# A change to a kernel

A Trainium2 kernel in raw Bass. Each change is traced through the code before it is run; then its result is given, and at the end why.

## The inputs

From the reference program:

~~~python
D_MODEL = 1024
BATCH = 1
SEQ = 256
DEPTH = 4
CHUNK = 64
N_MIXERS = 3
EPS = 1e-6
D_FF = 4 * D_MODEL
MEM_LEN = 256
X_HEADS = 4
X_HEAD_DIM = 256
X_WIDTH = X_HEADS * X_HEAD_DIM
SSM_D_INNER = 2 * D_MODEL
SSM_HEAD_DIM = 64
SSM_HEADS = SSM_D_INNER // SSM_HEAD_DIM
SSM_GROUPS = 8
SSM_HPG = SSM_HEADS // SSM_GROUPS
SSM_STATE = 128
SSM_CONV = 4
SSM_BC = SSM_GROUPS * SSM_STATE
SSM_CONV_DIM = SSM_D_INNER + 2 * SSM_BC
SSM_IN = SSM_D_INNER + SSM_CONV_DIM + SSM_HEADS + X_WIDTH
DIFF_HEADS = 8
DIFF_HEAD_DIM = 64
DIFF_V_DIM = 2 * DIFF_HEAD_DIM
DIFF_QK = DIFF_HEADS * 2 * DIFF_HEAD_DIM
DIFF_WIDTH = DIFF_HEADS * DIFF_V_DIM
DIFF_IN = 2 * DIFF_QK + DIFF_WIDTH + X_WIDTH
Q_BLOCK = 128
SGU_BLOCK = 128
SGU_GROUPS = 8
SGU_WIDTH = D_MODEL
SGU_GROUP_DIM = SGU_WIDTH // SGU_GROUPS
SGU_IN = 2 * SGU_WIDTH + X_WIDTH
N_SSM = (DEPTH + 2) // 3
N_DIFF = (DEPTH + 1) // 3
N_SGU = DEPTH // 3
kernel_name = 'hybrid_streaming_encoder_trunk'
~~~

The reference program's inputs, by name, type and shape:

~~~text
x: float32 [1, 256, 1024]
mem: float32 [1, 256, 1024]
norm_mix: float32 [4, 1024]
norm_ffn: float32 [4, 1024]
mem_norm: float32 [1024]
w_mem_kv: float32 [4, 1024, 2048]
xq_norm: float32 [4, 256]
xk_norm: float32 [4, 256]
w_ff1: float32 [4, 1024, 4096]
w_ff2: float32 [4, 4096, 1024]
w_in_ssm: float32 [2, 1024, 7200]
ssm_conv_w: float32 [2, 4, 4096]
ssm_conv_b: float32 [2, 4096]
ssm_dt_bias: float32 [2, 32]
ssm_a_log: float32 [2, 32]
ssm_d: float32 [2, 32]
ssm_gate_norm: float32 [2, 2048]
w_out_ssm: float32 [2, 3072, 1024]
w_in_diff: float32 [1, 1024, 4096]
diff_q_norm: float32 [1, 64]
diff_k_norm: float32 [1, 64]
diff_lq1: float32 [1, 64]
diff_lk1: float32 [1, 64]
diff_lq2: float32 [1, 64]
diff_lk2: float32 [1, 64]
diff_sub_norm: float32 [1, 128]
w_out_diff: float32 [1, 2048, 1024]
w_in_sgu: float32 [1, 1024, 3072]
sgu_v_norm: float32 [1, 1024]
sgu_w_s: float32 [1, 8, 128, 128]
sgu_b_s: float32 [1, 8, 128]
w_out_sgu: float32 [1, 2048, 1024]
~~~

## The kernel

This version passes the check below. Parts that the changes do not touch are left out, as marked.

~~~python
import math
from contextlib import ExitStack
import numpy as np
import concourse.bass as bass
from concourse import mybir
F32 = mybir.dt.float32
F32R = mybir.dt.float32r
I32 = mybir.dt.int32
ALU = mybir.AluOpType
ACT = mybir.ActivationFunctionType
AX = mybir.AxisListType
P = 128
D, SEQ, DEPTH, DFF = 1024, 256, 4, 4096
MEM = 256
TT = SEQ // P
XH, XD = 4, 256
DIN, SH, SG, SHD, SN, TAPS = 2048, 32, 8, 64, 128, 4
HPG = SH // SG
GW = DIN // SG
BC = SG * SN
XBC = DIN + 2 * BC
DH, DHD = 8, 64
SGG, SGW = 8, 128
EPS = 1e-6
COLS = 512
UK = 2
UNIT = UK * COLS
RING = 4
KIND = [i % 3 for i in range(DEPTH)]
SSM, DIFF, SGU = 0, 1, 2
MIXT = {SSM: DIN // P, DIFF: D // P, SGU: D // P}
CROSS0 = 16
LAMBDA_INIT = 0.8 - 0.6 * math.exp(-0.3 * 1)
RSQRT_SEED = float(0x5F3759DF)
PC = {}
# ... lines 36 to 40 left out
NPC = _n
RW = {"dt_bias": 0, "a_log": 64, "ssm_d": 128, "lq1": 192, "lk1": 256, "lq2": 320, "lk2": 384}
NRW = 448
CN = {"ident": 0, "upto": 128, "after": 256, "dist": 384, "sgu_mask": 384 + 384}
NCN = CN["sgu_mask"] + 128
class Job:
    def __init__(self, plan, banks, act, dve):
        self.banks, self.readers = banks, (act, dve)
        self.done = self.act = self.dve = 0
        self.before = []
        for b in banks:
            old = plan.last.get(b)
            if old is not None and old not in self.before:
                assert old.is_read(), (b, len(plan.steps))
                self.before.append(old)
            plan.last[b] = self
    def is_read(self):
        return self.done and (self.act or not self.readers[0]) and (self.dve or not self.readers[1])
    def finish(self, plan):
        plan.n_jobs += 1
        self.done = plan.n_jobs
    def read_act(self, plan):
        if self.readers[0]:
            plan.n_act += 1
            self.act = plan.n_act
    def read_dve(self, plan):
        if self.readers[1]:
            plan.n_dve += 1
            self.dve = plan.n_dve
class Plan:
    def __init__(self):
        self.steps, self.units, self.release = [], [], []
        self.n_jobs = self.n_act = self.n_dve = self.n_used = 0
        self.last, self.pair, self.misc = {}, 1, (4, 5, 6, 7)
        self.misc_at = 0
        self.threads, self.parts, self.n = [], {}, {}
        self.build()
    def count(self, what):
        self.n[what] = self.n.get(what, 0) + 1
        return self.n[what]
    def step(self, kind, **kw):
        kw["kind"] = kind
        kw.setdefault("w", len(self.units))
        self.steps.append(kw)
        return kw
    def stream_job(self, act, dve):
        self.pair ^= 1
        return Job(self, (2 * self.pair, 2 * self.pair + 1), act, dve)
    def misc_job(self, act, dve, read=True):
        for _ in range(len(self.misc)):
            self.misc_at += 1
            bank = self.misc[self.misc_at % len(self.misc)]
            if bank not in self.last or self.last[bank].is_read():
                break
        job = Job(self, (bank,), act, dve)
        job.finish(self)
        if read:
            job.read_act(self)
            job.read_dve(self)
        return job
    def spawn(self, thread, delay=0):
        entry = [delay, thread, len(self.units)]
        self.threads.append(entry)
        if delay == 0:
            self.advance(entry)
    def advance(self, entry):
        while entry[0] <= 0:
            try:
                entry[0] = next(entry[1])
            except StopIteration:
                self.threads.remove(entry)
                return
    def tick(self, early=False):
        for entry in list(self.threads):
            if early or entry[2] < len(self.units):
                entry[0] -= 1
                self.advance(entry)
    def until(self, there):
        for _ in range(100):
            if there():
                return
            self.tick(early=True)
        assert False
# ... lines 124 to 136 left out
    def block(self, form, src, weight, col, job, then):
        for n in range(4):
            self.unit(form, src, (weight, n * UK, col), job, n == 0, n == 3, self.parts[src][n], ((2 * n, 2 * n + 1),) * 2,
                      then=then if n == 3 else None)
    def evac(self, job, evac, **kw):
        job.read_act(self)
        job.read_dve(self)
        return self.step("evac", job=job, evac=evac, **kw)
    def turn(self, src, m, dst, hi, lo, gain, ready):
        job = self.misc_job(True, True)
        self.step("turn", src=src, m=m, dst=dst, hi=hi, lo=lo, gain=gain, ready=ready, job=job)
        return job
    def sum_squares(self, src, nb, x_dve=0):
        self.step("ssq", src=src, nb=nb, n=self.count("ssq"), x_dve=x_dve, rms=self.n.get("rms", 0))
    def rms(self, what):
        n = self.count("rms")
        self.step("rms", what=what, n=n, ssq=self.n["ssq"])
        return n
# ... lines 155 to 160 left out
        def rest():
            yield 1
            job.read_dve(self)
            self.step("norm_mul", job=job, groups=groups, r=r)
            yield 3
            for m in range(2):
                tj = self.misc_job(True, False)
                self.step("nt_turn", m=m, nt=job.dve, dst=dst, tile=tile + 2 * m, gain=gain, job=tj)
            self.ready[dst, tile // 4] = tj.act
            self.turning = False
        self.spawn(rest())
    def normed(self, src, weight, col, groups, r, dst, n, gain):
        job = self.stream_job(True, True)
        self.block("nat", src, weight, col, job, lambda: self.row_norm(job, groups, r, dst, 4 * n, gain))
    def plain(self, form, src, weight, col, evac, **kw):
        job = self.stream_job(True, False)
        self.block(form, src, weight, col, job, lambda: self.evac(job, evac, **kw))
        return job
    def key(self, i, n):
        self.normed("mem", ("w_mem_kv", i), n * COLS, 2, ("m", self.r_m), "kT", n, ("xk", i))
    def value(self, i, n):
        self.v_act[n] = self.plain("nat", "mem", ("w_mem_kv", i), (2 + n) * COLS, "v", nb=n, r=("m", self.r_m))
    def query(self, i, weight, col, n, r):
        self.normed("hT", weight, col + n * COLS, 2, r, "qT", n, ("xq", i))
# ... lines 185 to 202 left out
    def cross(self, i, spacing):
        for h in range(XH):
            self.spawn(self.head(i, h))
            yield spacing
# ... lines 207 to 213 left out
        def start():
            for nb in range(2):
                self.sum_squares("mem", nb)
            yield 1
            self.r_m = self.rms("mem")
            for nb in range(2):
                self.sum_squares("x", nb)
            yield 1
            yield from self.x_norm(0)
# ... lines 223 to 232 left out
    def x_norm(self, i):
        r = self.rms("x")
        n = self.count("xn")
        self.step("xn", n=n, rms=r)
        yield 4
        for m in range(4):
            self.parts["hT"].append(self.turn("xn", m, "hT", (2 * m, 2 * m + 1), (2 * m, 2 * m + 1), ("norm_mix", 8 * i + 2 * m), ("xn_new", n)))
            if m % 2:
                yield 1
    def accumulators(self):
        a = Job(self, (2 * self.pair ^ 2, (2 * self.pair ^ 2) + 1), False, True)
        b = Job(self, (2 * self.pair, 2 * self.pair + 1), False, True)
        return a, b
# ... lines 246 to 249 left out
        def added(job, nb):
            job.read_dve(self)
            self.step("x_add", job=job, nb=nb, r=r)
        def first_turns():
            if what == "turn":
                self.parts["hT"] = []
                for m in range(2):
                    self.parts["hT"].append(self.turn("x", m, "hT", (2 * m, 2 * m + 1), (2 * m, 2 * m + 1), (gain[0], gain[1] + 2 * m),
                                                      ("dve_free", a.dve)))
# ... lines 259 to 264 left out
        def rest():
            yield 1
            for m in (2, 3):
                self.parts["hT"].append(self.turn("x", m, "hT", (2 * m, 2 * m + 1), (2 * m, 2 * m + 1), (gain[0], gain[1] + 2 * m),
                                                  ("dve_free", b.dve)))
            self.misc = (4, 5, 6, 7)
            for nb in range(2):
                self.sum_squares("x", nb, self.x_halves[nb])
            yield 1
            self.r_x = self.rms("ffn" if gain[0] == "norm_ffn" else "x")
        def scale_first(i):
            for nb in range(2):
                self.sum_squares("x", nb, self.x_halves[nb])
            yield from self.x_norm(i)
# ... lines 279 to 289 left out
        def unit(n, job, nb, last, then):
            key, tile, at = order[n]
            self.until(lambda: key in self.parts)
            self.unit("nat", "act", (name, tile, nb * COLS), job, n == 0, last, self.parts[key], at, then=then)
# ... lines 294 to 306 left out
        def relu2(job, b):
            nf = self.count("ff")
            job.read_act(self)
            job.read_dve(self)
            self.step("relu2", job=job, nf=nf, b=b)
            def rest():
                yield 1
                self.step("ff_split", nf=nf, b=b, f=job.dve)
            self.spawn(rest())
        def up(b):
            job = Job(self, up_banks[b % 2], True, True)
            self.block("feat", "hT", ("w_ff1", i), b * COLS, job, lambda: relu2(job, b))
        def unit(b, k, job, nb, last, then):
            t0 = (4 * b + k) % 24
            self.unit("nat", "act", (("w_ff2", i), 4 * b + k, nb * COLS), job, b == 0 and k == 0, last, None, ((t0, t0 + 1),) * 2,
                      nf=i * nblk + b + 1, then=then)
        def down(b):
            if b == 0:
                acc.extend(self.accumulators())
            for k in (0, 2):
                for nb in range(2):
                    unit(b, k, acc[nb], nb, False, None)
# ... lines 329 to 368 left out
        def conv_block(ft):
            job = self.stream_job(True, True)
            def taps():
                self.step("conv", l=l, ft=ft, half=0, job=job, n=self.count("conv"))
                self.spawn(silu(job, ft))
            self.block("feat", "hT", w, DIN + ft * P, job, taps)
# ... lines 375 to 403 left out
        def group_norm(gs):
            n = self.count("gn")
            self.step("group_r", what=SSM, n=n, first=gs[0] * TT, count=len(gs) * TT, squares=("yg_sq", l * SG + gs[-1] + 1))
            yield 1
            for g in gs:
                k = self.count("mix")
                self.step("group_scale", g=g, gn=n)
                yield 1
                self.parts["mix", g] = self.turn("mix", g, "act", (g, 8 + g), (g, 8 + g), ("gate", 16 * l + 2 * g), ("mix_new", k))
# ... lines 413 to 431 left out
    def dt_chain(self, i, l, job):
        job.read_dve(self)
        self.step("dt", job=job)
        yield 1
        tj = self.misc_job(False, True)
        self.step("dt_turn", l=l, n=l + 1, dtT=job.dve, job=tj)
        yield 1
        self.step("dt_soft", l=l, n=l + 1, expa=self.n["expa"])
        yield 2
        job = self.misc_job(True, False)
        self.step("decay", n=l + 1, job=job)
        self.decay_act = job.act
# ... lines 444 to 447 left out
        def lam():
            self.step("lam", n=self.count("expa"))
            yield 0
# ... lines 451 to 468 left out
        def heads():
            for h in range(DH):
                while ("dq", h // 4) not in self.ready or ("dk", h // 4) not in self.ready or h // 4 not in dv_act:
                    yield 1
                self.spawn(one(h))
                yield 4
        def o_norm(half):
            n = self.count("gn")
            self.step("group_r", what=DIFF, n=n, first=8 * half, count=8, squares=("act_free", o_act[4 * half + 3]))
            yield 1
            k = self.count("mix")
            self.step("o_scale", half=half, gn=n)
            yield 1
            for m in range(2 * half, 2 * half + 2):
                self.parts["mix", m] = self.turn("mix", m, "act", (2 * m, 2 * m + 1), (8 + 2 * m, 9 + 2 * m), ("dsub", 0), ("mix_new", k))
# ... lines 484 to 502 left out
        def load():
            self.step("sgu_load", nf=self.n["ff"])
            yield 2
            self.step("sgu_mask")
        self.spawn(load(), 2)
        u_act = {}
        def squares(job, nb):
            yield 1
            self.step("sgu_red", nb=nb, n=nb + 1)
            if nb == 1:
                yield 1
                n = self.count("gn")
                self.step("group_r", what=SGU, n=n, first=0, count=16, squares=None)
                for t in range(TT):
                    for nb in range(2):
                        yield 1
                        self.step("sgu_scale", t=t, nb=nb, gn=n, last=t == 1 and nb == 1)
        def mixing():
            for half in range(2):
                jobs = []
                for t in range(TT):
                    jobs.append(self.misc_job(False, True))
                    self.step("sgu_mix", t=t, half=half, u_act=u_act[half], job=jobs[-1])
                    yield 1
                for m in range(2 * half, 2 * half + 2):
                    at = (2 * m, 2 * m + 1)
                    self.parts["mix", m] = self.turn("mix", m, "act", at, at, None, ("dve_free", jobs[-1].dve))
                    yield 1
        for n in (2, 3):
            job = self.plain("nat", "hT", w, n * COLS, "gelu", nb=n, r=r)
            self.step("sgu_sq", nb=n - 2, v_act=job.act)
            self.spawn(squares(job, n - 2))
        for n in (0, 1):
            u_act[n] = self.plain("nat", "hT", w, n * COLS, "gelu", nb=n, r=r).act
        self.spawn(mixing(), 2)
        for n in range(2):
            self.query(i, w, 2 * D, n, r)
        self.key(i, 0)
        self.key(i, 1)
        self.spawn(self.cross(i, 2), 1)
        self.value(i, 0)
        self.value(i, 1)
        mix = [(("mix", m), 2 * m, ((2 * m, 2 * m + 1),) * 2) for m in range(4)]
        cross = [(("cross", h), 8 + 2 * h, ((CROSS0 + 2 * h, CROSS0 + 2 * h + 1),) * 2) for h in range(XH)]
        self.out_projection(i, l, SGU, mix + cross)
def bass_trunk(nc, A, out):
    plan = Plan()
    steps, NU = plan.steps, len(plan.units)
    ctx = ExitStack()
    with ctx:
        at = [-(-nc.sbuf_base // 64) * 64]
        def sb(name, shape, dt=F32, offset=None):
            size = -(-int(np.prod(shape[1:])) * (2 if dt == mybir.dt.bfloat16 else 4) // 32) * 32
            if offset is None:
                offset = at[0]
                at[0] += size
            return nc.alloc_sbuf_tensor_at(name, shape, dt, offset=offset)
        def here():
            return at[0]
        x = sb("x", [P, TT, D])
        o_hT = here()
        hT = (sb("hT_hi", [P, 8, SEQ], F32R), sb("hT_lo", [P, 8, SEQ], F32R))
        o_act = here()
        act_hi = sb("act_hi", [P, 24, SEQ], F32R)
        act_lo = sb("act_lo", [P, 24, SEQ], F32R)
        actT = (act_hi, act_lo)
        memT = (sb("memT_hi", [P, 8, MEM], F32R), sb("memT_lo", [P, 8, MEM], F32R))
        kT = sb("kT", [P, 8, MEM])
        v = sb("v", [P, TT, D])
        raw = sb("raw", [P, RING, UNIT])
        w_hi_t = sb("w_hi_t", [P, RING, UNIT], F32R)
        w_lo_t = sb("w_lo_t", [P, RING, UNIT], F32R)
        mix = sb("mix", [P, TT, DIN])
        qT = sb("qT", [P, 8, SEQ])
        consts = sb("consts_sb", [P, NCN])
        pc = sb("percol_sb", [P, NPC])
        rw = sb("rows_sb", [P, NRW])
        st = sb("stats", [P, 248])
        nt = sb("nt", [P, TT, COLS])
        o_s1 = here()
        at[0] += 4096
        o_s2 = here()
        at[0] += 8192
        xdt = sb("xdt", [P, TT, GW])
        xw = sb("xw", [P, GW])
        yo = sb("yo", [P, GW])
        Bn = sb("Bn", [P, P])
        hst = sb("hst", [P, GW])
        cbm = sb("cbm", [P, TT, P])
        junk = sb("junk", [P, GW], mybir.dt.bfloat16)
        assert here() <= nc.sbuf_usable_end, here() - nc.sbuf_usable_end
        bcT = sb("bcT", [P, 16, SEQ], F32, o_act)
        xs = sb("xs", [P, TT, DIN], F32, o_act + 24 * SEQ * 4)
        dqT = sb("dqT", [P, 8, SEQ], F32, o_act)
        dkT = sb("dkT", [P, 8, SEQ], F32, o_act + 8 * SEQ * 4)
        dv = sb("dv", [P, TT, D], F32, o_act + 24 * SEQ * 4)
        xp = sb("xp", [P, 2, 2 * SEQ], F32, o_hT)
        xpT = sb("xpT", [P, 2, 2 * SEQ], F32, o_hT + 4096)
        xsT = sb("xsT", [P, 4, SEQ], F32, o_s1)
        mv = sb("mv", [P, TT, HPG * P], F32, o_s2)
        E = sb("E", [P, TT, HPG * P], F32, o_s2 + 4096)
        dS = sb("dS", [P, 2, 2, 384], F32, o_s2)
        daT = sb("daT", [P, 384], F32, o_s2 + 6144)
        rf = [sb("rf0", [P, 4 * SEQ], F32, o_s1), sb("rf1", [P, 4 * SEQ], F32, o_s2)]
        wsT = sb("wsT", [P, SGG, P], F32, o_s1)
        sgain = sb("sgain", [P, D], F32, o_s2)
        cur = [0]
        def stat(n):
            cur[0] += n
            assert cur[0] <= 248
            return st[:, cur[0] - n:cur[0]]
        ss4, ss = stat(4), stat(2)
        r_m, r_x, r_ff = stat(2), stat(2), stat(2)
        ta, tb = stat(16), stat(16)
        ssn, r_nt = stat(16), stat(16)
        xnb, xsum, xrs = stat(4), stat(4), stat(2)
        dnb, dsm, drs = stat(8), stat(8), stat(4)
        ssy, r_y = stat(16), stat(16)
        gq8, gx16, gsub, lam, lam2 = stat(1), stat(8), stat(1), stat(2), stat(1)
        expa, decay = stat(32), stat(64)
        dts = [xdt[:, k // 4, 64 * (k % 4):64 * (k % 4) + 64] for k in range(8)]
        dt_keep = sb("dt_keep", [P, 128])
        dt_v, adt = dt_keep[:, 0:64], dt_keep[:, 64:128]
        dtT = sb("dtT", [P, SEQ], F32, o_s1)
        assert here() <= nc.sbuf_usable_end, here() - nc.sbuf_usable_end
        ps = ctx.enter_context(nc.psum_tensor("ps", [P, 8, 512], F32))
        def sem(name):
            return ctx.enter_context(nc.semaphore(name))
        raw_in = [sem(f"raw_in{s}") for s in range(RING)]
        w_hi, w_used = sem("w_hi"), sem("w_used")
        w_lo = [sem("w_lo_even"), sem("w_lo_odd")]
        job_done, act_free, dve_free = sem("job_done"), sem("act_free"), sem("dve_free")
        mem_in, ident_in, pc_in, consts_in, rows_in, x_in, stored = [sem(n) for n in ("mem_in", "ident_in", "pc_in", "consts_in", "rows_in", "x_in", "stored")]
        act_chain, dve_chain = sem("act_chain"), sem("dve_chain")
        setup_done, expa_done = sem("setup_done"), sem("expa_done")
        sumsq, r_new, xn_new = sem("sumsq"), sem("r_new"), sem("xn_new")
        conv_in, conv_out = sem("conv_in"), sem("conv_out")
        dt_abs, dt_exp, adt_new = sem("dt_abs"), sem("dt_exp"), sem("adt_new")
        mv_new, m_new, xdt_new, yg_new, yg_sq = sem("mv_new"), sem("m_new"), sem("xdt_new"), sem("yg_new"), sem("yg_sq")
        gr_new, mix_new, x_pn = sem("gr_new"), sem("mix_new"), sem("x_pn")
        d_nb, d_p, d_a = sem("d_nb"), sem("d_p"), sem("d_a")
        ff_hi, ff_lo = sem("ff_hi"), sem("ff_lo")
        sg_in, sg_w, sg_sq, sg_v = sem("sg_in"), sem("sg_w"), sem("sg_sq"), sem("sg_v")
        ready_sems = {"mem_in": mem_in, "xn_new": xn_new, "mix_new": mix_new, "dve_free": dve_free}
        ident = consts[:, CN["ident"]:CN["ident"] + P]
        upto = consts[:, CN["upto"]:CN["upto"] + P]
        after = consts[:, CN["after"]:CN["after"] + P]
        dist = consts[:, CN["dist"]:CN["dist"] + 384]
        sgu_mask = consts[:, CN["sgu_mask"]:CN["sgu_mask"] + P]
        def col(name, k=0):
            return pc[:, PC[name] + k:PC[name] + k + 1]
        def src_view(name):
            return {"mem": mix[:, :, D:2 * D], "xn": mix[:, :, 0:D], "x": x[:, :, :], "mix": mix[:, :, :]}[name]
        T = {"memT": memT, "hT": hT, "act": actT}
        R = {"m": r_m, "x": r_x}
        def gains(step):
            g = step["gain"]
            if g is None:
                return None
            if g[0] == "dsub":
                return [gsub, gsub]
            return [col(g[0], g[1]), col(g[0], g[1] + 1)]
        def turn_gains(step):
            name, i = step["gain"]
            if name == "dq":
                return [gq8, gq8]
            if name == "dk":
                return [col("dk"), col("dk")]
            if name == "xq":
                return [gx16[:, 2 * i:2 * i + 1], gx16[:, 2 * i + 1:2 * i + 2]]
            return [col("xk", 2 * i), col("xk", 2 * i + 1)]
        block = ctx.enter_context(nc.Block())
        @block.sync
        def _(sp):
            half = D // 2
            m_in = A["mem"].rearrange("a (t p) d -> p (a t) d", p=P)
            x_rows = A["x"].rearrange("a (t p) d -> p (a t) d", p=P)
            sp.dma_start(consts[:, 0:P], A["consts"][:, 0:P]).then_inc(ident_in, 16)
            sp.dma_start(mix[:, :, D:2 * D], m_in).then_inc(mem_in, 16)
            sp.dma_start(raw[:, 0, :], A["wstream"][0]).then_inc(raw_in[0], 16)
            sp.dma_start(pc[:, :], A["percol"]).then_inc(pc_in, 16)
            for u in range(1, RING):
                sp.dma_start(raw[:, u, :], A["wstream"][u]).then_inc(raw_in[u], 16)
            sp.dma_start(x[:, :, :], x_rows).then_inc(x_in, 16)
            sp.dma_start(rw[:, :], A["rows"].partition_broadcast(P)).then_inc(rows_in, 16)
            sp.dma_start(consts[:, P:], A["consts"][:, P:]).then_inc(consts_in, 16)
            with sp.Fori(1, NU // RING) as it:
                for s in range(RING):
                    sp.wait_ge(w_lo[s % 2], it * (RING // 2) + ((s - RING) // 2 + 1))
                    sp.dma_start(raw[:, s, :], A["wstream"][bass.ds(it * RING + s, 1)].rearrange("a p n -> p (a n)"))\
                        .then_inc(raw_in[s], 16)
            for u in range(NU // RING * RING, NU):
                sp.wait_ge(w_lo[u % 2], (u - RING) // 2 + 1)
                sp.dma_start(raw[:, u % RING, :], A["wstream"][u]).then_inc(raw_in[u % RING], 16)
            x_out = out.rearrange("a (t p) d -> p (a t) d", p=P)
            for nb, dve in enumerate(plan.x_halves):
                c = slice(nb * half, (nb + 1) * half)
                sp.wait_ge(dve_free, dve)
                sp.dma_start(x_out[:, :, c], x[:, :, c]).then_inc(stored, 16)
            sp.wait_ge(stored, 32)
        @block.gpsimd
        def _(pool):
            def lo(slot):
                return pool.tensor_tensor(w_lo_t[:, slot, :], raw[:, slot, :], w_hi_t[:, slot, :].bitcast(F32), ALU.subtract)
            with pool.Fori(0, NU // RING) as it:
                for s in range(0, RING, 2):
                    pool.wait_ge(w_hi, it * RING + (s + 1))
                    lo(s).then_inc(w_lo[0], 1)
            for u in range(NU // RING * RING, NU, 2):
                pool.wait_ge(w_hi, u + 1)
                lo(u % RING).then_inc(w_lo[0], 1)
        @block.tensor
        def _(pe):
            def banks_free(job):
                for b in job.before:
                    if b.act:
                        pe.wait_ge(act_free, b.act)
                    if b.dve:
                        pe.wait_ge(dve_free, b.dve)
            def split(job):
                pe.wait_ge(act_free, job.act)
                pe.wait_ge(dve_free, job.dve)
            pe.wait_ge(ident_in, 16)
            for s in steps:
                k = s["kind"]
                if k == "mm":
                    job, u, first, last = s["job"], s["u"], s["first"], s["last"]
                    hi, lo = T[{"mem": "memT", "hT": "hT", "act": "act"}[s["src"]]]
                    if first:
                        banks_free(job)
                    if s["part"]:
                        split(s["part"])
                    if s["nf"]:
                        pe.wait_ge(ff_hi, s["nf"])
                        pe.wait_ge(ff_lo, s["nf"])
                    pe.wait_ge(w_hi, u + 1)
                    pe.wait_ge(w_lo[u % 2], u // 2 + 1)
                    wh, wl = w_hi_t[:, u % RING, :], w_lo_t[:, u % RING, :]
                    if s["form"] == "nat":
                        for t in range(TT):
                            o = ps[:, job.banks[t], :]
                            tok = slice(t * P, (t + 1) * P)
                            for c in range(UK):
                                ah, al = hi[:, s["at"][0][c], tok], lo[:, s["at"][1][c], tok]
                                n = slice(c * COLS, (c + 1) * COLS)
                                pe.matmul(o, ah, wh[:, n], start=first and c == 0, stop=False)
                                pe.matmul(o, ah, wl[:, n], start=False, stop=False)
                                mm = pe.matmul(o, al, wh[:, n], start=False, stop=last and c == UK - 1)
                    elif s["form"] == "feat":
                        for c in range(UK):
                            ah, al = hi[:, s["at"][0][c], :], lo[:, s["at"][1][c], :]
                            for f in range(4):
                                o = ps[:, job.banks[f // 2], (f % 2) * SEQ:(f % 2 + 1) * SEQ]
                                n = slice(c * COLS + f * P, c * COLS + (f + 1) * P)
                                pe.matmul(o, wh[:, n], ah, start=first and c == 0 and f % 2 == 0, stop=False, skip_group_check=True)
                                pe.matmul(o, wh[:, n], al, start=False, stop=False, skip_group_check=True)
                                mm = pe.matmul(o, wl[:, n], ah, start=False, stop=last and c == UK - 1, skip_group_check=True)
                    else:
                        o = ps[:, job.banks[0], 0:SEQ]
                        for kt in range(8):
                            n = slice(kt * P, (kt + 1) * P)
                            pe.matmul(o, wh[:, n], hi[:, kt, :], start=kt == 0, stop=False)
                            pe.matmul(o, wh[:, n], lo[:, kt, :], start=False, stop=False)
                            mm = pe.matmul(o, wl[:, n], hi[:, kt, :], start=False, stop=kt == 7)
                    mm.then_inc(w_used if plan.release[u][0] == "used" else job_done, 1)
                elif k == "turn":
                    banks_free(s["job"])
                    pe.wait_ge(ready_sems[s["ready"][0]], s["ready"][1])
                    src, m, b = src_view(s["src"]), s["m"], s["job"].banks[0]
                    for f in range(2):
                        for t in range(TT):
                            mm = pe.transpose(ps[:, b, f * SEQ + t * P:f * SEQ + (t + 1) * P], src[:, t, (2 * m + f) * P:(2 * m + f + 1) * P], ident)
                    mm.then_inc(job_done, 1)
                elif k == "nt_turn":
                    banks_free(s["job"])
                    pe.wait_ge(dve_free, s["nt"])
                    m, b = s["m"], s["job"].banks[0]
                    for f in range(2):
                        for t in range(TT):
                            mm = pe.transpose(ps[:, b, f * SEQ + t * P:f * SEQ + (t + 1) * P], nt[:, t, (2 * m + f) * P:(2 * m + f + 1) * P], ident)
                    mm.then_inc(job_done, 1)
                elif k == "dt_turn":
                    banks_free(s["job"])
                    pe.wait_ge(dve_free, s["dtT"])
                    for t in range(TT):
                        mm = pe.transpose(ps[:, s["job"].banks[0], t * SH:(t + 1) * SH], dtT[0:SH, t * P:(t + 1) * P], ident[0:SH, 0:SH])
                    mm.then_inc(job_done, 1)
                elif k == "decay":
                    banks_free(s["job"])
                    pe.wait_ge(consts_in, 16)
                    pe.wait_ge(adt_new, s["n"])
                    b = s["job"].banks[0]
                    pe.matmul(ps[:, b, 0:SH], after, adt[:, 0:SH], start=True, stop=True)
                    pe.matmul(ps[:, b, SH:2 * SH], upto, adt[:, SH:2 * SH], start=True, stop=True).then_inc(job_done, 1)
                elif k == "xs_turn":
                    pe.wait_ge(conv_out, s["conv"])
                    for t, job in enumerate(s["jobs"]):
                        banks_free(job)
                        for f in range(4):
                            mm = pe.transpose(ps[:, job.banks[0], f * P:(f + 1) * P], xsT[:, f, t * P:(t + 1) * P], ident)
                        mm.then_inc(job_done, 1)
                elif k == "ssd_a":
                    g, n = s["g"], s["n"]
                    for b in range(TT):
                        job = s["jobs"]["S", b]
                        banks_free(job)
                        pe.wait_ge(mv_new, n + 1)
                        pe.matmul(ps[:, job.banks[0], :], after, mv[:, b, :], start=True, stop=True).then_inc(job_done, 1)
                        job = s["jobs"]["C", b]
                        banks_free(job)
                        pe.wait_ge(conv_out, s["conv"])
                        tok = slice(b * P, (b + 1) * P)
                        pe.matmul(ps[:, job.banks[0], 0:P], bcT[:, g, tok], bcT[:, 8 + g, tok], start=True, stop=True).then_inc(job_done, 1)
                    job = s["jobs"]["B"]
                    banks_free(job)
                    pe.transpose(ps[:, job.banks[0], 0:P], bcT[:, g, 0:P], ident).then_inc(job_done, 1)
                elif k == "ssd_b":
                    g, n, jobs = s["g"], s["n"], s["jobs"]
                    banks_free(jobs["H"])
                    pe.wait_ge(xdt_new, n + 1)
                    pe.wait_ge(act_free, s["bn"])
                    pe.matmul(ps[:, jobs["H"].banks[0], 0:GW], Bn[:, :], xw[:, :], start=True, stop=True).then_inc(job_done, 1)
                    for b in range(TT):
                        job = jobs["Y", b]
                        banks_free(job)
                        pe.wait_ge(m_new, 2 * n + b + 1)
                        for h in range(HPG):
                            c0 = h * P - (h % 2) * SHD
                            mm = pe.matmul(ps[:, job.banks[0], c0:c0 + P], E[:, b, h * P:(h + 1) * P],
                                           xdt[:, b, (h // 2) * P:(h // 2 + 1) * P], start=True, stop=True, skip_group_check=True)
                        mm.then_inc(job_done, 1)
                elif k == "ssd_o":
                    g, job = s["g"], s["job"]
                    banks_free(job)
                    pe.wait_ge(act_free, s["h_act"])
                    pe.matmul(ps[:, job.banks[0], 0:GW], bcT[:, 8 + g, P:2 * P], hst[:, :], start=True, stop=True).then_inc(job_done, 1)
                elif k == "d_score":
                    h = s["h"]
                    pe.wait_ge(act_free, s["qk"])
                    for m, job in enumerate(s["jobs"]):
                        banks_free(job)
                        r = slice(m * DHD, (m + 1) * DHD)
                        pe.matmul(ps[:, job.banks[0], 0:P], dqT[r, h, 0:P], dkT[r, h, 0:P], start=True, stop=True, skip_group_check=True)
                        pe.matmul(ps[:, job.banks[0], P:P + SEQ], dqT[r, h, P:2 * P], dkT[r, h, :], start=True, stop=True,
                                  skip_group_check=True).then_inc(job_done, 1)
                elif k == "d_turn":
                    h, job = s["h"], s["job"]
                    banks_free(job)
                    pe.wait_ge(d_a, h + 1)
                    a, b = dS[:, h % 2, 0, :], job.banks[0]
                    pe.transpose(ps[:, b, 0:P], a[:, 0:P], ident)
                    pe.transpose(ps[:, b, P:2 * P], a[:, P:2 * P], ident)
                    pe.transpose(ps[:, b, 2 * P:3 * P], a[:, 2 * P:3 * P], ident).then_inc(job_done, 1)
                elif k == "d_av":
                    h, job = s["h"], s["job"]
                    banks_free(job)
                    pe.wait_ge(act_free, s["dT"])
                    pe.wait_ge(act_free, s["dv"])
                    c, b = slice(h * P, (h + 1) * P), job.banks[0]
                    pe.matmul(ps[:, b, 0:P], daT[:, 0:P], dv[:, 0, c], start=True, stop=True, skip_group_check=True)
                    pe.matmul(ps[:, b, P:2 * P], daT[:, P:2 * P], dv[:, 0, c], start=True, stop=False, skip_group_check=True)
                    pe.matmul(ps[:, b, P:2 * P], daT[:, 2 * P:3 * P], dv[:, 1, c], start=False, stop=True,
                              skip_group_check=True).then_inc(job_done, 1)
                elif k == "sgu_mix":
                    t, half, job = s["t"], s["half"], s["job"]
                    banks_free(job)
                    pe.wait_ge(sg_w, 1)
                    pe.wait_ge(sg_v, 1)
                    for q in range(4):
                        g = 4 * half + q
                        mm = pe.matmul(ps[:, job.banks[0], q * P:(q + 1) * P], wsT[:, g, :],
                                       mix[:, t, D + g * P:D + (g + 1) * P], start=True, stop=True, skip_group_check=True)
                    mm.then_inc(job_done, 1)
                elif k == "x_score":
                    banks_free(s["job"])
                    pe.wait_ge(act_free, s["qk"])
                    for t in range(TT):
                        for c in range(2):
                            mm = pe.matmul(ps[:, s["job"].banks[0], t * MEM:(t + 1) * MEM], qT[:, 2 * s["h"] + c, t * P:(t + 1) * P],
                                           kT[:, 2 * s["h"] + c, :], start=c == 0, stop=c == 1, skip_group_check=True)
                    mm.then_inc(job_done, 1)
                elif k == "x_turn":
                    banks_free(s["job"])
                    pe.wait_ge(x_pn, s["n"] + 1)
                    p = xp[:, s["n"] % 2, :]
                    for c in range(2):
                        for t in range(TT):
                            mm = pe.transpose(ps[:, s["job"].banks[0], c * SEQ + t * P:c * SEQ + (t + 1) * P],
                                              p[:, t * MEM + c * P:t * MEM + (c + 1) * P], ident)
                    mm.then_inc(job_done, 1)
                elif k == "x_out":
                    banks_free(s["job"])
                    pe.wait_ge(act_free, s["pT"])
                    pe.wait_ge(act_free, s["v"])
                    pT = xpT[:, s["n"] % 2, :]
                    for c in range(2):
                        for mt in range(2):
                            e0 = s["h"] * XD + c * P
                            mm = pe.matmul(ps[:, s["job"].banks[0], c * SEQ:(c + 1) * SEQ], v[:, mt, e0:e0 + P],
                                           pT[:, mt * SEQ:(mt + 1) * SEQ], start=mt == 0, stop=mt == 1, skip_group_check=True)
                    mm.then_inc(job_done, 1)
        @block.scalar
        def _(act):
            links = [0]
            cast = [0]
            def link(ins):
                links[0] += 1
                ins.then_inc(act_chain, 1)
                act.wait_ge(act_chain, links[0])
            def cast_to(n):
                while cast[0] < min(n, NU):
                    u = cast[0]
                    act.wait_ge(raw_in[u % RING], 16 * (u // RING + 1))
                    if u >= RING:
                        kind, value = plan.release[u - RING]
                        act.wait_ge(w_used if kind == "used" else job_done, value)
                        act.wait_ge(w_lo[u % 2], (u - RING) // 2 + 1)
                    act.activation(w_hi_t[:, u % RING, :], raw[:, u % RING, :], ACT.Copy).then_inc(w_hi, 1)
                    cast[0] += 1
            def scale_of(s):
                if not s["r"]:
                    return lambda t: 1.0
                act.wait_ge(r_new, s["r"][1])
                return lambda t: R[s["r"][0]][:, t:t + 1]
# ... lines 927 to 1099 left out
        def _(dve):
            links = [0]
            def link(ins):
                links[0] += 1
                ins.then_inc(dve_chain, 1)
                dve.wait_ge(dve_chain, links[0])
            def rsqrt(y, total, width):
                n = total.shape[-1]
                m, b = ta[:, 0:n], tb[:, 0:n]
                link(dve.tensor_scalar(m, total, 1.0 / width, EPS, ALU.mult, ALU.add))
                link(dve.tensor_scalar(b.bitcast(I32), m.bitcast(I32), 1, None, ALU.logical_shift_right))
                link(dve.tensor_scalar(y.bitcast(I32), b.bitcast(I32), -1.0, RSQRT_SEED, ALU.mult, ALU.add))
                for n in range(3):
                    link(dve.tensor_tensor(b, m, y, ALU.mult))
                    link(dve.scalar_tensor_tensor(out=b, in0=b, scalar=-0.5, in1=y, op0=ALU.mult, op1=ALU.mult))
                    ins = dve.scalar_tensor_tensor(out=y, in0=b, scalar=1.5, in1=y, op0=ALU.add, op1=ALU.mult)
                    if n < 2:
                        link(ins)
                return ins
            def over(a, groups, width):
                return a.unsqueeze(2).to_broadcast([P, groups, width])
            def heads(a, n=HPG):
                return a.rearrange("p (h c) -> p h c", h=n)
            odd = [1]
            def lo_to(n):
                while odd[0] < min(n, NU):
                    u = odd[0]
                    dve.wait_ge(w_hi, u + 1)
                    dve.tensor_tensor(w_lo_t[:, u % RING, :], raw[:, u % RING, :], w_hi_t[:, u % RING, :].bitcast(F32), ALU.subtract)\
                        .then_inc(w_lo[1], 1)
                    odd[0] += 2
            dve.wait_ge(pc_in, 16)
            for s in steps:
# ... lines 1133 to 1138 left out
                elif k == "lam":
                    dve.wait_ge(expa_done, s["n"])
                    link(dve.tensor_tensor(lam2, lam[:, 1:2], lam[:, 0:1], ALU.subtract))
                    link(dve.tensor_scalar(lam2, lam2, -LAMBDA_INIT, None, ALU.add))
                elif k == "lam_dot":
                    dve.wait_ge(rows_in, 16)
                    for m in range(2):
                        a, b = RW["lq%d" % (m + 1)], RW["lk%d" % (m + 1)]
                        link(dve.tensor_tensor(rw[:, a:a + 64], rw[:, a:a + 64], rw[:, b:b + 64], ALU.mult))
                        dve.tensor_reduce(lam[:, m:m + 1], rw[:, a:a + 64], AX.X, ALU.add).then_inc(setup_done, 1)
                elif k == "rms":
                    dve.wait_ge(sumsq, s["ssq"])
                    link(dve.tensor_reduce(ss, ss4.rearrange("p (t n) -> p t n", t=TT), AX.X, ALU.add))
                    if s["what"] == "ffn":
                        link(dve.tensor_scalar(ss, ss, 1.0 / D, EPS, ALU.mult, ALU.add))
                        dve.reciprocal(r_ff, ss).then_inc(r_new, 1)
                    else:
# ... lines 1156 to 1172 left out
                elif k == "norm_mul":
                    job, ng = s["job"], s["groups"]
                    dve.wait_ge(act_free, job.act)
                    if ng != 2:
                        link(dve.tensor_reduce(ssn[:, 0:TT * ng], nt[:, :, :].rearrange("p t (g c) -> p (t g) c", g=ng), AX.X, ALU.add))
                    link(rsqrt(r_nt[:, 0:TT * ng], ssn[:, 0:TT * ng], COLS // ng))
                    if s["r"]:
# ... lines 1180 to 1188 left out
                elif k == "conv":
# ... lines 1190 to 1195 left out
                    for d in range(1, TAPS):
                        for f in (2 * h, 2 * h + 1):
                            c = s["l"] * TAPS * 32 + (TAPS - 1 - d) * 32 + s["ft"] + f
                            ins = dve.scalar_tensor_tensor(out=dst[:, f, d:SEQ], in0=ps[:, job.banks[h], (f % 2) * SEQ:(f % 2 + 1) * SEQ - d],
                                                           scalar=col("conv_w", c), in1=dst[:, f, d:SEQ], op0=ALU.mult, op1=ALU.add)
                        if d < TAPS - 1:
                            link(ins)
# ... lines 1203 to 1207 left out
                elif k == "dt_turn":
# ... lines 1209 to 1211 left out
                    bias = rw[:, RW["dt_bias"] + SH * s["l"]:RW["dt_bias"] + SH * (s["l"] + 1)].unsqueeze(1).to_broadcast([P, TT, SH])
                    dve.tensor_tensor(heads(acc, TT), heads(ps[:, s["job"].banks[0], 0:2 * SH], TT), bias, ALU.add).then_inc(dve_free, 1)
                    dve.wait_ge(dve_free, s["job"].dve)
                    link(dve.tensor_scalar(big, acc, 0.0, None, ALU.max))
                    dve.scalar_tensor_tensor(out=raw_dt, in0=acc, scalar=-1.0, in1=acc, op0=ALU.mult, op1=ALU.max).then_inc(dt_abs, 1)
                elif k == "dt_soft":
                    ee, den, z, z2, acc, big = dts[1], dts[2], dts[3], dts[4], dts[5], dts[6]
                    dve.wait_ge(dt_exp, s["n"])
                    link(dve.tensor_scalar(den, ee, 2.0, None, ALU.add))
                    link(dve.reciprocal(den, den))
                    link(dve.tensor_tensor(z, ee, den, ALU.mult))
                    link(dve.tensor_tensor(z2, z, z, ALU.mult))
                    link(dve.tensor_scalar(acc, z2, 1.0 / 17, None, ALU.mult))
                    for o in (15, 13, 11, 9, 7, 5, 3):
                        link(dve.scalar_tensor_tensor(out=acc, in0=acc, scalar=1.0 / o, in1=z2, op0=ALU.add, op1=ALU.mult))
                    link(dve.scalar_tensor_tensor(out=acc, in0=acc, scalar=1.0, in1=z, op0=ALU.add, op1=ALU.mult))
                    link(dve.scalar_tensor_tensor(out=dt_v, in0=acc, scalar=2.0, in1=big, op0=ALU.mult, op1=ALU.add))
                    dve.wait_ge(expa_done, s["expa"])
                    ea = expa[:, :].unsqueeze(1).to_broadcast([P, TT, SH])
# ... lines 1231 to 1265 left out
                elif k == "ssd_b":
                    g, jobs = s["g"], s["jobs"]
                    for b in range(TT):
# ... lines 1269 to 1271 left out
                        y = ps[:, job.banks[0], :].rearrange("p (h c) -> p h c", h=HPG)[:, :, 0:SHD]
                        dve.tensor_tensor(heads(c), y, heads(c), ALU.add).then_inc(dve_free, 1)
                        dve.wait_ge(dve_free, job.dve)
                elif k == "ssd_o":
# ... lines 1276 to 1280 left out
                    c = xs[:, 1, g * GW:(g + 1) * GW]
                    link(dve.tensor_tensor(c, c, yo[:, :], ALU.add))
                    dve.wait_ge(act_free, s["z_act"])
                    for b in range(TT):
# ... lines 1285 to 1299 left out
                elif k == "d_score":
                    h = s["h"]
                    dve.wait_ge(consts_in, 16)
                    for m, job in enumerate(s["jobs"]):
                        dve.wait_ge(job_done, job.done)
                        ins = dve.scalar_tensor_tensor(out=dS[:, h % 2, m, :], in0=dist, scalar=2.0 ** -(h + 1), in1=ps[:, job.banks[0], 0:384],
                                                       op0=ALU.mult, op1=ALU.add)
                        ins.then_inc(dve_free, 1)
                        dve.wait_ge(dve_free, job.dve)
# ... lines 1309 to 1313 left out
                elif k == "d_norm":
# ... lines 1315 to 1324 left out
                    for t, c in parts:
                        ins = dve.scalar_tensor_tensor(out=a0[:, c], in0=a0[:, c], scalar=drs[:, t:t + 1], in1=a1[:, c], op0=ALU.mult, op1=ALU.add)
                    ins.then_inc(d_a, 1)
                elif k == "sgu_mask":
# ... lines 1329 to 1331 left out
                elif k == "sgu_red":
                    nb = s["nb"]
                    dve.wait_ge(sg_sq, s["n"])
                    sq = qT[:, 4 * nb:4 * nb + 4, :].rearrange("p a b -> p (a b)")
                    link(dve.tensor_reduce(ssy[:, 8 * nb:8 * nb + 8], heads(sq, 8), AX.X, ALU.add))
                elif k == "sgu_scale":
                    t, nb = s["t"], s["nb"]
# ... lines 1339 to 1345 left out
                elif k == "sgu_mix":
# ... lines 1347 to 1349 left out
                    for q in range(4):
                        g = 4 * half + q
                        u = mix[:, t, g * P:(g + 1) * P]
                        ins = dve.scalar_tensor_tensor(out=u, in0=ps[:, job.banks[0], q * P:(q + 1) * P], scalar=col("b_s", g), in1=u,
                                                       op0=ALU.add, op1=ALU.mult)
                    ins.then_inc(dve_free, 1)
                elif k == "x_score":
# ... lines 1357 to 1387 left out
                elif k == "x_add":
# ... lines 1389 to 1392 left out
                    for t in range(TT):
                        c = x[:, t, s["nb"] * COLS:(s["nb"] + 1) * COLS]
                        if s["r"]:
                            ins = dve.scalar_tensor_tensor(out=c, in0=ps[:, job.banks[t], :], scalar=r_ff[:, t:t + 1], in1=c, op0=ALU.mult, op1=ALU.add)
                        else:
                            ins = dve.tensor_tensor(c, ps[:, job.banks[t], :], c, ALU.add)
                    ins.then_inc(dve_free, 1)
            lo_to(NU)
def columns(a):
    return np.ascontiguousarray(a.reshape(-1, P).T)
# ... lines 1403 to 1415 left out
def kernel(**inputs):
# ... lines 1417 to 1438 left out
    aps = {k[3:]: nc.dram_tensor(k, v.shape, F32, kind="ExternalInput").ap() for k, v in arrays.items()}
    out = nc.dram_tensor("out_0", a["x"].shape, F32, kind="ExternalOutput").ap()
# ... lines 1441 to 1444 left out
~~~

## The check

Each version is built for the chip and then run in the instruction-level simulator with its race detector on. The run must end, and the outputs must be finite and agree with the reference within bounds. A version can fail by a data race, a semaphore race, a deadlock, NaN or inf, wrong values, a read of memory that it has not written, or a refusal by the build. The simulator fills memory that was never written with NaN and refuses most reads of bytes that still belong to an earlier tile.

## Change 1, to the kernel above

~~~diff
--- before.py
+++ after.py
@@ -700,8 +700,23 @@
                 sp.wait_ge(dve_free, dve)
                 sp.dma_start(x_out[:, :, c], x[:, :, c]).then_inc(stored, 16)
             sp.wait_ge(stored, 32)
+        pt = sb("pt", [P, 8], F32, o_s1)
+        pch = sem("pch")
         @block.gpsimd
         def _(pool):
+            a, b, c = pt[:, 0:2], pt[:, 2:4], pt[:, 4:6]
+            pool.memset(pt[:, :], 3.0).then_inc(pch, 1)
+            pool.wait_ge(pch, 1)
+            pool.tensor_scalar(a, c, 1.0 / 64, EPS, ALU.mult, ALU.add).then_inc(pch, 1)
+            pool.wait_ge(pch, 2)
+            pool.tensor_scalar(c.bitcast(I32), a.bitcast(I32), -0.5, RSQRT_SEED, ALU.mult, ALU.add).then_inc(pch, 1)
+            pool.wait_ge(pch, 3)
+            pool.tensor_tensor(b, a, c, ALU.mult).then_inc(pch, 1)
+            pool.wait_ge(pch, 4)
+            pool.scalar_tensor_tensor(out=b, in0=b, scalar=-0.5, in1=c, op0=ALU.mult, op1=ALU.mult).then_inc(pch, 1)
+            pool.wait_ge(pch, 5)
+            pool.scalar_tensor_tensor(out=c, in0=b, scalar=1.5, in1=c, op0=ALU.add, op1=ALU.mult).then_inc(pch, 1)
+            pool.wait_ge(pch, 6)
             def lo(slot):
                 return pool.tensor_tensor(w_lo_t[:, slot, :], raw[:, slot, :], w_hi_t[:, slot, :].bitcast(F32), ALU.subtract)
             with pool.Fori(0, NU // RING) as it:
~~~

### Trace

1. The diff has three parts.
 - `pt = sb("pt", [P, 8], F32, o_s1)` makes a 32-byte-per-partition view at the start of the 4096-byte region `o_s1`.
 - `pch = sem("pch")` makes one new semaphore, entered after `nc.Block()`.
 - The GpSimd body gains one memset and five arithmetic instructions on `pt`, each incrementing `pch` by 1. Waits for 1 to 6 stand between them and after the last. The old `lo` loops are unchanged.

2. Space. `sb` with an explicit `offset` does not advance `at[0]`, so `here()` stays the same. The view covers bytes 0 to 31 of a region sized by `at[0] += 4096`. It fits, and no other buffer moves.

3. Names. `pt`, `a`, `b` and `c` are new. The last three are local to `_(pool)`. Inside that function `lo` and the loops use `slot`, `it`, `s`, `u`, `w_lo_t`, `raw` and `w_hi_t`, none of which is rebound. The tensor name `"pt"` does not repeat a printed one; `"percol_sb"` is the tensor behind `pc`. Nothing is shadowed.

4. Written before read. `pool.memset(pt[:, :], 3.0)` fills columns 0 to 7.
 - The first `tensor_scalar` reads `c` = columns 4:6, which hold 3.0, and writes `a` = columns 0:2.
 - The integer step reads `a` and writes `c`.
 - The `tensor_tensor` reads `a` and `c` and writes `b` = columns 2:4.
 - The two `scalar_tensor_tensor` instructions read only `b` and `c`.
 Every source has a writer under the same name.

5. Order inside the chain. Does each reader follow its writer's completion? The Trainium skill's GPSIMD page warns that consecutive Pool instructions are no barrier between cores and asks for a wait on the producer's semaphore. Here the memset takes `pch` to 1 and `wait_ge(pch, 1)` follows. The next ones give 2 and wait 2, 3 and 3, 4 and 4, 5 and 5, and the last gives 6 and waits 6. Only one increment is outstanding at any time, and only GpSimd touches `pch`. No wait can be met by a different increment, and no wait asks for more than the queue has already issued.

6. Values. `a` = 3/64 + 1e-6 ≈ 0.046876, whose bit pattern is about 0x3D400000 ≈ 1.0276e9. Times -0.5 plus 0x5F3759DF ≈ 1.5975e9 gives about 1.0837e9. That is near 0x40980000, a float of about 4.75. The true value 1/sqrt(0.046876) is about 4.62. Then `b` = 0.223 and, after the next line, -0.5 · 0.223 · 4.75 ≈ -0.529. Then `c` = (−0.529 + 1.5) · 4.75 ≈ 4.61. No NaN or infinity appears, and the integer result lies inside int32.

7. Operand legality. All operands are fp32 or int32 views of SBUF at 4-byte multiples, with no PSUM, so the ban on GpSimd in PSUM is not touched. Operands of each instruction start at partition 0. `tensor_tensor` on `pool` already runs in `lo`. `tensor_scalar` and `scalar_tensor_tensor` on `pool` are new in the printed lines. The int32 views get `mult` and `add`, the same operator pair that `rsqrt` runs on VectorE. The shift of `rsqrt` is not used, so no bitwise operator is paired with arithmetic. Would the build refuse `scalar_tensor_tensor` on this engine? The Trainium skill does not say, and no printed line settles it. It stays an open risk rather than a finding.

8. Other users of `o_s1`. The printed aliases are `xsT`, `rf[0]`, `wsT` and `dtT`. Can one of them be touched while the chain still writes `pt`? GpSimd passes `pool.wait_ge(pch, 6)` before its first `lo(0).then_inc(w_lo[0], 1)`. PE, at unit 0, runs `pe.wait_ge(w_lo[u % 2], u // 2 + 1)` = `w_lo[0] >= 1`. Every later `job_done` or `w_used` from a streamed unit therefore follows the whole chain.
 - `dtT`: its step `dt` takes the job of a streamed weight block. Its writer is in left-out lines, but `dt_turn` on PE reads it after `dve_free`. Data of that job exists only after unit 0.
 - `xsT`: written in `conv` from `ps[:, job.banks[h], ...]`, which needs a matmul done after unit 0.
 - `rf[0]`: belongs to the feed-forward job, after the first mixer.
 - `wsT`: its `sgu_load` carries `nf=self.n["ff"]`, so it comes after earlier feed-forward work; its waits are left out.
 All four are ordered behind `w_lo[0]` = 1 where the printed lines show their inputs.

9. Early scratch. Early steps are `ssq` of `mem` and `x`, whose engine code is left out. If it wrote an alias of `o_s1` before any product it would be unordered with `pt`. Printed lines do not show the destination. `rf[0]` would suit it badly, because `x` sums are taken while the feed-forward units run. No race is established.

10. Other startup work. The six DMAs before the ring loads go to `consts`, `mix`, `raw`, `pc` and other own buffers, none at `o_s1`. `lam_dot` writes `rw` and `lam`. ScalarE's `cast_to` writes `w_hi_t` after `raw_in`. None touches the 32 bytes.

11. Progress. The chain waits on nothing outside GpSimd, so it ends and then the old loop runs. `w_hi` merely accumulates meanwhile: with no release, ScalarE casts units 0 to 3, then blocks on `w_lo`. The first trip waits for `w_hi >= 1` and `>= 3`. A middle trip, `it` = 5, waits for 21 and 23, and the last trip follows the same formula. Those counts are unchanged, and the delay closes no cycle.

12. Scope of `pch`. It is entered after the block and leaves before it on exit of `ctx`. No printed line reuses it. What the exit emits is the builder's own matter and cannot be charged as a fault.

13. Weighing. No certain fault is found. The results in `pt` are not read by any printed line, so outputs should be unchanged. The riskiest access is the write to `pt` over `dtT` and `xsT`, closed by `wait_ge(pch, 6)` ahead of the first `w_lo[0]` increment and PE's wait on it. The residual risk is first a build refusal of the new GpSimd instruction forms, then an unseen early use of `o_s1`. The forecast is that the version passes.

Verdict before the run: it passes the check (chance of passing: 66 in 100).

### Result

The version was refused by the build.

~~~text
ValueError: I-169: Engine Pool is invalid for TensorScalarPtr instruction. Must be DVE. A scalar_tensor_tensor runs only on the Vector engine (DVE), and the compiler refuses the program. Use nc.vector.scalar_tensor_tensor
  line 1456, in kernel: bass_trunk(nc, aps, out)
  line 705, in bass_trunk: @block.gpsimd
  line 716, in _: pool.scalar_tensor_tensor(out=b, in0=b, scalar=-0.5, in1=c, op0=ALU.mult, op1=ALU.mult).then_inc(pch, 1)
~~~

## Trying a fix

Step 7 left this as an open risk, and the message settles it: `scalar_tensor_tensor` runs only on the Vector engine, so the build refuses it on Pool. Line 716 is the first of the two forms that the change adds to the GpSimd body, `out=b` with scalar -0.5; the second, `out=c` with scalar 1.5, has the same fault behind it. Lines 705 and 1456 only enclose it. The two `tensor_scalar` lines and the `tensor_tensor` above were traced before line 716 without a refusal. A repair has to keep the Newton step on GpSimd and form b = a·c·c, then -0.5·b + 1.5, then its product with c, from those accepted forms. Moving the two instructions to VectorE would take the chain off the engine that the change chose. Three instructions replace two, so `pch` must reach 7. The remaining printed `scalar_tensor_tensor` calls are on `dve`.

~~~diff
--- before.py
+++ after.py
@@ -714,8 +714,10 @@
             pool.tensor_tensor(b, a, c, ALU.mult).then_inc(pch, 1)
             pool.wait_ge(pch, 4)
-            pool.scalar_tensor_tensor(out=b, in0=b, scalar=-0.5, in1=c, op0=ALU.mult, op1=ALU.mult).then_inc(pch, 1)
+            pool.tensor_tensor(b, b, c, ALU.mult).then_inc(pch, 1)
             pool.wait_ge(pch, 5)
-            pool.scalar_tensor_tensor(out=c, in0=b, scalar=1.5, in1=c, op0=ALU.add, op1=ALU.mult).then_inc(pch, 1)
+            pool.tensor_scalar(b, b, -0.5, 1.5, ALU.mult, ALU.add).then_inc(pch, 1)
             pool.wait_ge(pch, 6)
+            pool.tensor_tensor(c, b, c, ALU.mult).then_inc(pch, 1)
+            pool.wait_ge(pch, 7)
             def lo(slot):
                 return pool.tensor_tensor(w_lo_t[:, slot, :], raw[:, slot, :], w_hi_t[:, slot, :].bitcast(F32), ALU.subtract)
~~~

Both refused instructions are gone, and the replacements use forms that the build took earlier in the same body. The seventh increment is followed by its own wait, ahead of the first `w_lo[0]` increment. The values stay near b = 1.06, then 0.97, then c = 4.61. What the refusal may have hidden is an early left-out use of `o_s1`, or trouble with `pch` being released before the block closes. Neither has printed evidence, so a pass is likely. Chance of passing: 84 in 100.

The patched version passed the check.

The run confirms that the three replacement forms build on GpSimd and that no second fault that the check sees was hidden. No printed line outside the chain reads `pt`, so the comparison of the outputs does not test the values of the chain. The patched version was not run on a chip. The patch cures the refusal. It keeps the Newton step and its engine, gives up no overlap that the change had, and costs one more instruction and a wait for 7. The forecast's "near b = 1.06" starts from the rounded 4.75; with 4.73 it is about 1.05.

## Why change 1 failed

The rule that decides the case is one of engines, not of operands: the build accepts `scalar_tensor_tensor` on VectorE alone, and the message is its source. Before the change these lines were safe because the GpSimd body issued only the `pool.tensor_tensor` of `lo`, and the fused form stood only under `dve.`. The int32 arithmetic on GpSimd stands unchanged in the patched version, so it was not at fault.

On a chip. The build refuses this version, so no program exists and nothing reaches a chip.

The trace in hindsight. Step 7 met the place. It noted that `scalar_tensor_tensor` on `pool` was new in the printed lines, asked whether the build would refuse it, and left it as "an open risk rather than a finding". Step 13 ranked it first among the risks and still forecast a pass. The printed code gave a hint, not proof: every `scalar_tensor_tensor` in the printed lines of the kernel before the change is issued as `dve.`, and the old GpSimd body issues only `pool.tensor_tensor`. The same hint applied to `tensor_scalar`, which the build took, so the rule on the engine had to be known.

Step 6 holds within its rounding: 1.5975e9 minus 0.5138e9 gives 1.0837e9, as written. The pattern is nearer 0x409759DF, a float of about 4.73 where the step has 4.75, and the end value of about 4.61 holds.

Step 10 miscounts the loads: ten DMAs are issued before the `sp.Fori` loop, four of them into `raw` and six into other buffers. None goes to `o_s1`, so its conclusion holds.

Step 11 says that ScalarE blocks on `w_lo` after units 0 to 3. In `cast_to` the wait for unit 4 on `raw_in[0]` to reach 32 comes first, and SP issues that load only once `w_lo[0]` is 1. While the chain holds `w_lo[0]` at 0, ScalarE can get no further than that wait; the waits on `plan.release` and on `w_lo` come after it. The conclusion that no cycle closes is unaffected.

To carry over. When a change issues on GpSimd instructions of kinds that the kernel had issued on VectorE, check each instruction kind against the engines that accept it, apart from its operands; `scalar_tensor_tensor` is accepted only on VectorE.
